# Seven-product (Strassen-Winograd) quarter scheme: new product order, in-place weight sums, sums carried in PSUM, and a new slot choice for raw weight tiles

A Trainium2 kernel in Tile, reviewed for correctness before it was run.

## The reference

~~~python
import math
import jax, jax.numpy as jnp
from jax import lax
import numpy as np
D_MODEL = 2048
BATCH = 1
SEQ = 256
DEPTH = 1
HEAD_DIM = 128
ATTN_Q_HEADS = 16
ATTN_KV_HEADS = 4
ATTN_GROUP = ATTN_Q_HEADS // ATTN_KV_HEADS
IDX_HEADS = 16
IDX_DIM = 64
TOPK_MAX = 256
Q_BLOCK = 128
RET_HEADS = 8
RET_QK_DIM = 128
RET_V_DIM = 256
RET_CHUNK = 128
ROPE_BASE = 10000.0
D_FF = 4 * D_MODEL
EPS = 1e-6
ATTN_W = ATTN_Q_HEADS * HEAD_DIM
KV_W = ATTN_KV_HEADS * HEAD_DIM
IDX_Q_W = IDX_HEADS * IDX_DIM
RET_QK_W = RET_HEADS * RET_QK_DIM
RET_V_W = RET_HEADS * RET_V_DIM
IN_SPLITS = (ATTN_W, KV_W, KV_W, IDX_Q_W, IDX_DIM, IDX_HEADS,
             RET_QK_W, RET_QK_W, RET_V_W, RET_V_W, D_MODEL, D_MODEL)
D_IN = ATTN_W + 2 * KV_W + IDX_Q_W + IDX_DIM + IDX_HEADS + 2 * RET_QK_W + 2 * RET_V_W + 2 * D_MODEL
kernel_name = "hybrid_dsa_retention_gated_block"
def split_offsets():
    return np.cumsum(np.array(IN_SPLITS))[:-1].tolist()
def rms_norm(x, g):
    xf = x.astype(jnp.float32)
    r = lax.rsqrt(jnp.mean(xf * xf, axis=-1, keepdims=True) + EPS)
    return (xf * r).astype(x.dtype) * g
def rotary_tables(S, dtype):
    pos = jnp.arange(S, dtype=jnp.float32)
    inv_freq = ROPE_BASE ** (-jnp.arange(0, RET_QK_DIM, 2, dtype=jnp.float32) / RET_QK_DIM)
    ang = pos[:, None] * inv_freq[None, :]
    return jnp.cos(ang)[:, None, :].astype(dtype), jnp.sin(ang)[:, None, :].astype(dtype)
def rotate(x, cos, sin):
    x1, x2 = jnp.split(x, 2, axis=-1)
    return jnp.concatenate([x1 * cos - x2 * sin, x2 * cos + x1 * sin], axis=-1)
def dsa_attention(q, k, v, iq, ik, iw, topk):
    B, S = q.shape[0], q.shape[1]
    n_blocks = S // Q_BLOCK
    scale = HEAD_DIM ** -0.5
    kpos = jnp.arange(S)
    gather = jax.vmap(lambda t, i: t[i])
    def block(i):
        start = i * Q_BLOCK
        qb = lax.dynamic_slice_in_dim(q, start, Q_BLOCK, axis=1)
        iqb = lax.dynamic_slice_in_dim(iq, start, Q_BLOCK, axis=1)
        iwb = lax.dynamic_slice_in_dim(iw, start, Q_BLOCK, axis=1)
        qpos = start + jnp.arange(Q_BLOCK)
        logits = jnp.einsum('bqhd,bsd->bqhs', iqb, ik)
        score = jnp.einsum('bqh,bqhs->bqs', iwb, jax.nn.relu(logits)).astype(jnp.float32)
        causal = kpos[None, :] <= qpos[:, None]
        score = jnp.where(causal[None], score, -jnp.inf)
        _, idx = lax.top_k(score, topk)
        valid = idx <= qpos[None, :, None]
        kg = gather(k, idx)
        vg = gather(v, idx)
        qg = qb.reshape(B, Q_BLOCK, ATTN_KV_HEADS, ATTN_GROUP, HEAD_DIM)
        s = jnp.einsum('bqgrd,bqkgd->bqgrk', qg, kg).astype(jnp.float32) * scale
        s = jnp.where(valid[:, :, None, None, :], s, -jnp.inf)
        p = jax.nn.softmax(s, axis=-1).astype(v.dtype)
        o = jnp.einsum('bqgrk,bqkgd->bqgrd', p, vg)
        return o.reshape(B, Q_BLOCK, ATTN_W)
    out = lax.map(block, jnp.arange(n_blocks))
    return jnp.moveaxis(out, 0, 1).reshape(B, S, ATTN_W)
def retention_chunkwise(q, k, v, log_gamma):
    B, S, H, Dk = q.shape
    Dv = v.shape[-1]
    C = RET_CHUNK
    n = S // C
    dt = v.dtype
    def chunks(t):
        return t.reshape(B, n, C, H, t.shape[-1]).transpose(0, 1, 3, 2, 4)
    qc, kc, vc = chunks(q), chunks(k), chunks(v)
    pos = jnp.arange(C, dtype=jnp.float32)
    lg = log_gamma.astype(jnp.float32)
    diff = pos[:, None] - pos[None, :]
    decay = jnp.where(diff[None] >= 0, jnp.exp(lg[:, None, None] * jnp.maximum(diff, 0.0)[None]), 0.0)
    xi = jnp.exp(lg[:, None] * (pos[None, :] + 1.0))
    zeta = jnp.exp(lg[:, None] * (C - 1.0 - pos[None, :]))
    chunk_decay = jnp.exp(lg * C).astype(dt)
    inner = jnp.einsum('bnhid,bnhjd->bnhij', qc, kc) * decay.astype(dt)
    inner = jnp.einsum('bnhij,bnhje->bnhie', inner, vc)
    upd = jnp.einsum('bnhjd,bnhje->bnhde', kc * zeta[..., None].astype(dt), vc)
    def step(R, u):
        return u + chunk_decay[:, None, None] * R, R
    R0 = jnp.zeros((B, H, Dk, Dv), dt)
    _, R_prev = lax.scan(step, R0, jnp.moveaxis(upd, 1, 0))
    R_prev = jnp.moveaxis(R_prev, 0, 1)
    cross = jnp.einsum('bnhid,bnhde->bnhie', qc, R_prev) * xi[..., None].astype(dt)
    out = inner + cross
    return out.transpose(0, 1, 3, 2, 4).reshape(B, S, H, Dv)
def group_norm_heads(y, g, b):
    B, S = y.shape[0], y.shape[1]
    yf = y.astype(jnp.float32)
    mu = jnp.mean(yf, axis=-1, keepdims=True)
    var = jnp.mean(jnp.square(yf - mu), axis=-1, keepdims=True)
    yn = ((yf - mu) * lax.rsqrt(var + EPS)).astype(y.dtype)
    return yn.reshape(B, S, -1) * g + b
def setup_inputs(seed: int = 0) -> dict:
    key = jax.random.key(seed)
    ks = jax.random.split(key, 14)
    def w(k, shape, fan_in):
        return jax.random.normal(k, shape, jnp.float32) * fan_in ** -0.5
    def gain(k, shape):
        return 1.0 + 0.02 * jax.random.normal(k, shape, jnp.float32)
    return {
        "x": jax.random.normal(ks[0], (BATCH, SEQ, D_MODEL), jnp.float32),
        "ln1_g": gain(ks[1], (DEPTH, D_MODEL)),
        "w_in": w(ks[2], (DEPTH, D_MODEL, D_IN), D_MODEL),
        "q_norm_g": gain(ks[3], (DEPTH, HEAD_DIM)),
        "k_norm_g": gain(ks[4], (DEPTH, HEAD_DIM)),
        "ret_gn_g": gain(ks[5], (DEPTH, RET_V_W)),
        "ret_gn_b": 0.02 * jax.random.normal(ks[6], (DEPTH, RET_V_W), jnp.float32),
        "w_up_attn": w(ks[7], (DEPTH, ATTN_W, D_MODEL), ATTN_W),
        "w_up_ret": w(ks[8], (DEPTH, RET_V_W, D_MODEL), RET_V_W),
        "w_out": w(ks[9], (DEPTH, D_MODEL, D_MODEL), D_MODEL),
        "ln2_g": gain(ks[10], (DEPTH, D_MODEL)),
        "w_ff1": w(ks[11], (DEPTH, D_MODEL, D_FF), D_MODEL),
        "w_ff2": w(ks[12], (DEPTH, D_FF, D_MODEL), D_FF),
    }
def reference(x, ln1_g, w_in, q_norm_g, k_norm_g, ret_gn_g, ret_gn_b,
              w_up_attn, w_up_ret, w_out, ln2_g, w_ff1, w_ff2):
    B, S, _ = x.shape
    topk = min(TOPK_MAX, S // 4)
    cos, sin = rotary_tables(S, x.dtype)
    log_gamma = jnp.log(1.0 - jnp.exp2(-5.0 - jnp.arange(RET_HEADS, dtype=jnp.float32)))
    offsets = split_offsets()
    for l in range(DEPTH):
        h = rms_norm(x, ln1_g[l])
        proj = h @ w_in[l]
        aq, ak, av, iq, ik, iw, rq, rk, rv, rg, ga, gb = jnp.split(proj, offsets, axis=-1)
        aq = rms_norm(aq.reshape(B, S, ATTN_Q_HEADS, HEAD_DIM), q_norm_g[l])
        ak = rms_norm(ak.reshape(B, S, ATTN_KV_HEADS, HEAD_DIM), k_norm_g[l])
        av = av.reshape(B, S, ATTN_KV_HEADS, HEAD_DIM)
        iq = iq.reshape(B, S, IDX_HEADS, IDX_DIM)
        iw = iw * IDX_HEADS ** -0.5
        o_attn = dsa_attention(aq, ak, av, iq, ik, iw, topk)
        rq = rotate(rq.reshape(B, S, RET_HEADS, RET_QK_DIM), cos, sin)
        rk = rotate(rk.reshape(B, S, RET_HEADS, RET_QK_DIM), cos, sin) * RET_QK_DIM ** -0.5
        rv = rv.reshape(B, S, RET_HEADS, RET_V_DIM)
        y_ret = retention_chunkwise(rq, rk, rv, log_gamma)
        o_ret = jax.nn.silu(rg) * group_norm_heads(y_ret, ret_gn_g[l], ret_gn_b[l])
        merged = jax.nn.sigmoid(ga) * (o_attn @ w_up_attn[l]) + jax.nn.sigmoid(gb) * (o_ret @ w_up_ret[l])
        x = x + merged @ w_out[l]
        h2 = rms_norm(x, ln2_g[l])
        x = x + jnp.square(jax.nn.relu(h2 @ w_ff1[l])) @ w_ff2[l]
    return x
_drawn_inputs = setup_inputs
def setup_inputs(seed=0):
    import zlib
    import numpy as np
    out = dict(_drawn_inputs(seed))
    spreads = {}
    factors = {'ln1_g': 2.672,
     'q_norm_g': 8.0,
     'k_norm_g': 8.0,
     'ret_gn_g': 8.0,
     'ret_gn_b': 8.0,
     'ln2_g': 9.87}
    for name, (base, spread) in spreads.items():
        noise = np.random.default_rng([zlib.crc32(name.encode()), seed]).standard_normal(out[name].shape)
        drawn = base * np.exp(spread * noise) if base else spread * noise
        out[name] = __import__('jax').numpy.asarray(drawn.astype(out[name].dtype))
    for name, factor in factors.items():
        out[name] = (out[name] * factor).astype(out[name].dtype)
    return out
~~~

## The kernel before

This version passed the check below.

Parts that the change does not touch are left out, as marked.

~~~python
import math
from contextlib import ExitStack, nullcontext
import numpy as np
import concourse.bass as bass
import concourse.tile as tile
from concourse import mybir
from concourse._compat import with_exitstack
F32 = mybir.dt.float32
F32R = mybir.dt.float32r
I32 = mybir.dt.int32
U16 = mybir.dt.uint16
AF = mybir.ActivationFunctionType
ALU = mybir.AluOpType
AX = mybir.AxisListType
P = 128
D = 2048
S = 256
T = S // P
DK = D // P
BN = 512
HD = 128
NKV = 4
GRP = 4
IH = 16
ID = 64
RH = 8
RD = 128
RV = 256
DFF = 4 * D
KC, HC = 4, 2
FG = 8
NG = DFF // (FG * P)
TOPK = min(256, S // 4)
EPS = 1e-6
BIG = 1e30
GONE = -3e38
OFF_AQ, OFF_AK, OFF_AV, OFF_IQ = 0, 2048, 2560, 3072
OFF_RQ, OFF_RK, OFF_RV, OFF_RG, OFF_GA, OFF_GB = 4176, 5200, 6224, 8272, 10320, 12368
IN = 368
IW = 3 * IN
C_ID = 0
C_CM = 128
C_DEC = 256
C_END = 2304
def constants():
# ... lines 46 to 52 left out
    for h in range(RH):
        own, far = (np.exp((lg[h] * d).astype(np.float64)).astype(f) for d in (np.maximum(diff, 0), diff + f(P)))
        d = C_DEC + 2 * h * P
        c[:, d:d + P], c[:, d + P:d + 2 * P] = np.where(diff >= 0, own, f(0)), far
    inv = (10000.0 ** (-np.arange(0, RD, 2, dtype=np.float64) / RD)).astype(f)
    ang = (np.arange(S, dtype=f)[:, None] * inv[None, :]).astype(f).astype(np.float64)
# ... lines 59 to 66 left out
def stream():
# ... lines 68 to 75 left out
    cols("RK", OFF_RK, 2)
    for key, off in (("GA", OFF_GA), ("GB", OFF_GB)):
        for u in range(2):
            for q, (k0, i) in QUARTERS.items():
                b += [((q, (key, u), h), "w_in", k0 + h * KC, KC, off + (2 * u + i) * BN, BN) for h in range(HK // KC)]
    b += [(("UA", i), "w_up_attn", 0, DK, i * BN, BN) for i in range(4)]
    cols("RG", OFF_RG, 4)
# ... lines 83 to 86 left out
    for g in range(1, NG):
        for q, (k0, i) in QUARTERS.items():
            b += [((q, g, h), "w_ff1", k0 + h * KC, KC, g * FG * P + i * BN, BN) for h in range(HK // KC)]
    for g in range(NG):
        for i in range(D // BN):
            b += [(("F2", g, i, h), "w_ff2", g * FG + h * KC, KC, i * BN, BN) for h in F2_HALVES]
    return b
HK = DK // 2
QUARTERS = {"A": (0, 0), "B": (0, 1), "C": (HK, 1), "D": (HK, 0)}
X11, X12, X22, G5, G6, G3, G7, X21 = 0, 1, 2, 3, 4, 5, 6, 6
PRODUCTS = ((X11, "A"), (G5, "A"), (G7, "B"), (G3, "C"), (G6, "C"), (X12, "D"), (X22, "D"))
ORDER = (0, 1, 3, 2, 4, 5, 6)
SUMS = {3: ("A", "B", 0), 6: ("A", "B", 1), 9: ("B", "C", 0), 12: ("B", "C", 1),
        15: ("C", "A", 0), 18: ("C", "A", 1), 22: ("D", "C", 0), 25: ("D", "C", 1)}
TIED = {(("GA", 0), ("A", "B", 1)): 4, (("GA", 0), ("B", "C", 0)): 8, (("GA", 1), ("B", "C", 0)): 2, (("GA", 1), ("B", "C", 1)): 4,
        (1, ("A", "B", 1)): 4, (1, ("B", "C", 0)): 4, (1, ("C", "A", 0)): 4}
F2_HALVES = (1, 0)
F2_COLS = [(i, h) for h in F2_HALVES for i in range(2)] + [(i, h) for i in range(2, D // BN) for h in F2_HALVES]
def merged(g):
    f = iter([("F2", g - 1, i, h, s) for i, h in F2_COLS for s in range(KC // HC)])
    out = []
    for n, p in enumerate(ORDER):
        for h in range(HK // KC):
            out += [("Q", g, n, h, s) for s in range(KC // HC)]
            out.append(next(f))
        if p == 4:
            out.append(next(f))
    return out + list(f)
PAIR = (("UR", 0), ("UR", 1))
PARTS = ((0, 1), (2,), (3,))
F1_PARTS = ((1, (0, 1, 2)), (0, (0,)), (1, (3,)), (0, (1, 2, 3)))
BESIDE = {"GA": "UA", "GB": "RG"}
def beside(key, u):
    f = iter([((BESIDE[key], 2 * u + i), h, s) for i in (1, 0) for h in range(DK // KC) for s in range(KC // HC)])
    begin = (key, u) == ("GA", 0)
    out = [next(f) for _ in range(4 if begin else 0)]
    for n, p in enumerate(ORDER):
        for h in range(HK // KC):
            out += [("Q", (key, u), n, h, s) for s in range(KC // HC)]
            if not begin or 2 * n + h not in (0, 10, 13):
                out.append(next(f))
        if p == 4:
            out.append(next(f))
    return out + list(f)
@with_exitstack
def block_kernel(ctx, tc, cst, rot, xt, gains, w, x, ret_gn_g, ret_gn_b, out):
    nc = tc.nc
    x, out = x[0], out[0]
    cp = ctx.enter_context(tc.tile_pool(name="cp", bufs=1))
    wp = ctx.enter_context(tc.tile_pool(name="wp", bufs=1))
    rp = ctx.enter_context(tc.tile_pool(name="rp", bufs=1, side="right"))
    sp = ctx.enter_context(tc.tile_pool(name="sp", bufs=1, side="right"))
    px = ctx.enter_context(tc.tile_pool(name="px", bufs=1, side="right"))
    ap = [ctx.enter_context(tc.tile_pool(name="a0", bufs=1)), tc.alloc_tile_pool(name="a1", bufs=1, reuse_waits="tile")]
    ep = tc.alloc_tile_pool(name="ep", bufs=1, side="right", reuse_waits="tile")
    dp = ctx.enter_context(tc.tile_pool(name="dp", bufs=1, space=bass.MemoryType.DRAM))
    PS = {}
    def banks(**n):
        for pool in reversed(list(PS.values())):
            pool.release()
        PS.clear()
        for name, bufs in n.items():
            PS[name] = tc.alloc_tile_pool(name=name + str(len(uid)), bufs=bufs, space=bass.MemoryType.PSUM, reuse_waits="tile")
        uid.append(0)
    uid = [0]
    ONE = dict(pm=4, pt=2, pa=2)
    TWO = dict(pf=4, pq=3, pt=1)
    THREE = dict(pq=4, pf=4)
    banks(**ONE)
    W_NORM, W_SOFT, W_GN, W_CROSS, W_ROWS, W_LAST, W_QUERY, W_PROBS, W_INDEX = 3, 5, 7, 8, 7, 6, 5, 5, 5
    n_stg, n_mid, n_sm = 8, {"ep": 12, "e4": 20}, 24
    late = {"ep": ep, "stg": ep}
    n_stage = [0]
    def nm(s):
        uid[0] += 1
        return f"{s}_{uid[0]}"
    def stage(shape=(P, BN)):
        n_stage[0] += 1
        pool, bufs = (late["stg"], 2 if late["stg"] is not late.get("f2") else 4) if n_stage[0] % 4 == 0 and "stg" in late else (sp, n_stg - 2)
        return pool.tile(list(shape), F32, tag="stg", name=nm("stg"), bufs=bufs)
    def mid(shape, dtype=F32):
        return late["ep"].tile(list(shape), dtype, tag="mid", name=nm("mid"), bufs=n_mid[late["ep"].name])
    def small(w):
        return sp.tile([P, w], F32, tag="small", name=nm("small"), bufs=n_sm)
    def psum_t():
        return PS["pt"].tile([P, BN], F32, tag="pt", name=nm("pt"))
    def psum_a():
        return PS["pa"].tile([P, BN], F32, tag="pa", name=nm("pa"))
    def act_pair(slot):
        a = ap[slot].tile([P, DK, 2, S], F32R, tag="act", name=nm("act"))
        return a[:, :, 0, :], a[:, :, 1, :], a
    work = []
    def step():
        for g in list(work):
            if next(g, work) is work:
                work.remove(g)
# ... lines 183 to 185 left out
    gT = cp.tile([P, 2 * DK + 2], F32, name="gT")
# ... lines 187 to 189 left out
    xts = px.tile([P, DK, S], F32, tag="big2", name="xts")
    nc.scalar.dma_start(xts[:, :1, :], xt[:, :1, :])
    xsb = [stage() for _ in range(T * 4)]
    csb = cp.tile([P, C_DEC], F32, name="csb")
    ident = csb[:, C_ID:C_ID + P]
    cmk = csb[:, C_CM:C_CM + P]
    warm = cp.tile([P, P], F32, name="warm")
# ... lines 197 to 200 left out
    wout = small(8)
    nc.scalar.activation(wout, warm[:, :8], AF.Copy)
    nc.vector.memset(warm, 1.0)
    at, B, use, off = {}, {}, [], 0
    for key, name, _, nk, _, n in stream():
        B[key] = (nk, n)
        for h in range(nk // KC):
            at[key, h] = (w[off:off + KC * P * n].rearrange("(p c n) -> p c n", p=P, c=KC), n)
            if name != "w_ff2" and key[0] not in QUARTERS and key[0] not in BESIDE.values() and key not in PAIR and key[0] != "F1":
                use += [(z, h, s) for s in range(KC // HC) for z in {("AK", 0): (), ("I", 0): (("AK", 0), key)}.get(key, (key,))]
            off += KC * P * n
        if key == ("RG", 3):
# ... lines 213 to 220 left out
    def tile_of(item):
        if item[0] == "Q":
            return (PRODUCTS[ORDER[item[2]]][1], item[1], item[3]), 0
        if item[0] == "F2":
            return item[:4], 0
        return item[0], item[1]
    def sum_of(item):
        if item[0] == "Q":
            one = SUMS.get(4 * item[2] + 2 * item[3] + item[4])
            if one:
                return [((x, item[1], one[2]), 0) for x in one[:2]]
        return []
    loads, first_use = [], []
    for i, item in enumerate(use):
        for key in [tile_of(item)] + sum_of(item):
            if key not in loads[-64:]:
                loads.append(key)
                first_use.append(i)
    one, two = loads.index((("B", ("GA", 0), 1), 0)), loads.index((("UA", 1), 2))
    loads.insert(two, loads.pop(one))
    first_use.insert(two, min(first_use.pop(one), first_use[two]))
    assert one > two and len(loads) == len(set(loads)) == len(at)
    raws, parts, lows = {}, {}, []
    next_load, next_split, now, second_w, n_second = [0], [0], [0], [0], [0]
    quarter, fourth = {}, set()
    def ring(key):
        return key[0][0] in BESIDE.values() or (key[0][0] == "F2" and key[0][1] < NG - 1)
    LOAD_AHEAD, SPLIT_AHEAD = 8, 2
    HT = KC // HC
    XROWS = (3, 5, 6, 7)
    def load(i):
        key = loads[i]
        src, n = at[key]
        if ring(key):
            r = raws[key] = late["rawc"][:, second_w[0] % 2]
            second_w[0] += 1
        else:
            pool, tag, bufs = rp, "raw", 4
            if key[0][0] in QUARTERS:
                phase = type(key[0][1])
                quarter[phase] = quarter.get(phase, 0) + 1
                if (quarter[phase] - 1) % 6 >= 4:
                    pool, tag, bufs = late["f2"], "rawb", 2
            r = raws[key] = pool.tile([P, KC, BN], F32, tag=tag, name=nm("raw"), bufs=bufs)
        if i >= 2 * DK // KC:
            nc.sync.dma_start(r[:, :, :n], src)
        elif i % 2:
            (one, n0), k = at[loads[i - 1]], i // 2 * KC
            pieces = ((0, 1), (1, 1), (2, 2)) if i == 1 else ((0, 2), (2, 2))
            for c0, c in pieces:
                if k + c0:
                    nc.sync.dma_start(xts[:, k + c0:k + c0 + c, :], xt[:, k + c0:k + c0 + c, :])
                nc.sync.dma_start(raws[loads[i - 1]][:, c0:c0 + c, :n0], one[:, c0:c0 + c, :])
                if c0 + c > 1:
                    b0 = c0 // 2 * 2
                    nc.sync.dma_start(r[:, b0:c0 + c, :n], src[:, b0:c0 + c, :])
        if i in XROWS:
            for j, z in list(enumerate(xsb))[XROWS.index(i) * 2:][:2]:
                nc.sync.dma_start(z, x[j // 4 * P:(j // 4 + 1) * P, j % 4 * BN:(j % 4 + 1) * BN])
    def split(i):
        item = use[i]
        key, h = tile_of(item), item[-1]
        raw, n = raws[key], at[key][1]
        if sum_of(item):
            one, two = (raws[z] for z in sum_of(item))
            behind = TIED.get((item[1], SUMS[4 * item[2] + 2 * item[3] + item[4]]))
            with tc.issue_after(lows[-behind]) if behind else nullcontext():
                nc.vector.tensor_tensor(one, one, two, op=ALU.add)
        pool, bufs = wp, 3
        if i % 4 == 3 and "f1" in late and (late["f1_to"] is None or i < late["f1_to"]):
            pool, bufs = late["f1"], 1
            fourth.add(i)
        hi = pool.tile([P, HC, BN], F32R, tag="whi", name=nm("whi"), bufs=bufs)
        lo = pool.tile([P, HC, BN], F32R, tag="wlo", name=nm("wlo"), bufs=bufs)
        for c0, nk in ((0, 1), (1, 1)) if i < 4 else ((0, HC),):
            src = raw[:, h * HC + c0:h * HC + c0 + nk, :n]
            a, b = hi[:, c0:c0 + nk, :n], lo[:, c0:c0 + nk, :n]
            late["split"] = nc.scalar.activation(a, src, AF.Copy).ins
            lows.append(nc.vector.tensor_tensor(b, src, a.bitcast(F32), op=ALU.subtract).ins)
        parts[i] = (hi, lo)
    def room(i):
        return not ring(loads[i]) or second_w[0] - n_second[0] // HT < 2
    def depth(i):
        j = i + (3 - i) % 4
        return SPLIT_AHEAD + (j in fourth or (j == i + 3 and "f1" in late and (late["f1_to"] is None or j < late["f1_to"])))
    def ahead(i):
        for _ in range(2):
            while next_load[0] < len(loads) and first_use[next_load[0]] <= i + LOAD_AHEAD and room(next_load[0]):
                load(next_load[0])
                next_load[0] += 1
            while next_split[0] < min(len(use), i + depth(i) + 1):
                n_second[0] += ring(tile_of(use[next_split[0]]))
                split(next_split[0])
# ... lines 314 to 320 left out
    def run_block(key, act, before=None, ps=None, k0=0, k1=None):
        nk, n = B[key]
        ps = ps or [PS["pm"].tile([P, BN], F32, tag="pm", name=nm("pm")) for _ in range(T)]
# ... lines 324 to 330 left out
        return [p[:, :n] for p in ps]
    def products(ps, ws, xs, first, last, skip=False):
        hi, lo = ws
        for p, (h, l) in zip(ps, xs):
# ... lines 335 to 394 left out
    psK, psI = ([PS["pm"].tile([P, BN], F32, tag="pm", name=nm("pm")) for _ in range(T)] for _ in range(2))
# ... lines 396 to 400 left out
    r1 = cp.tile([P, T], F32, name="r1")
    nc.vector.tensor_copy(r1, rsqrt(ss, T, 1.0 / D))
    rows = [r1[:, t:t + 1] for t in range(T)]
    rho = cp.tile([P, 1], F32, name="rho")
    nc.vector.reciprocal(rho, rows[0])
    nc.vector.tensor_tensor(rho, rho, rows[1], op=ALU.mult)
    def evict(dst, ps, t, func=AF.Copy):
        nc.scalar.activation(dst, ps, func, scale=rows[t])
    def evicted(ps, t):
# ... lines 410 to 436 left out
    kT = ep.tile([P, NKV, S], F32, tag="kT", name="kT")
    vv = px.tile([P, 2, T, NKV * HD], F32R, tag="big2", name="vv")
    gqk = cp.tile([P, 1], F32, name="gqk")
# ... lines 440 to 446 left out
    def key_tile(t, a):
        for _ in range(2 * t):
            yield
        halves = ep.tile([P, BN], F32, tag="halves", name=nm("halves"), bufs=2)
# ... lines 451 to 453 left out
    iqs = ep.tile([P, T, IW], F32, tag="big", name="iqs")
    turned_iq = set()
    def index_tile(t, half):
        for _ in range(t if half else 4 + 2 * t):
            yield
        if "iqT" not in late:
            late["ik2"] = mid([P, T, 2, ID])
            late["iqT"] = ep.tile([P, IH // 2, S], F32, tag="a1", name="iqT")
# ... lines 462 to 472 left out
    def indexer():
        ik2, iqT = late["ik2"], late["iqT"]
        iw = cp.tile([P, T, IH], F32, name="iw")
# ... lines 476 to 527 left out
        for t in range(T):
            n = (t + 1) * P
            m = ep.tile([P, n], F32, tag=f"mb{t}", name=f"mb{t}")
# ... lines 531 to 535 left out
        keys = late["keys"] = ep.tile([P, 2, NKV, S], F32R, tag="a1", name="keys")
# ... lines 537 to 557 left out
    def attend_tile(j, t, qT, r):
# ... lines 559 to 591 left out
        if by_dma:
            halves = ep.tile([P, BN], F32, tag="halves", name=nm("halves"), bufs=2)
# ... lines 594 to 612 left out
    for j in range(NKV):
        ps = run_block(("AQ", j), of(hT))
        r = cp.tile([P, GRP * T], F32, name=nm("r"))
# ... lines 616 to 620 left out
    rqkd = dp.tile([P, 2, 2, T, BN], F32, name="rqkd")
    mgd, sgbd, sgd = (dp.tile([P, T, D], F32, name=z) for z in ("mgd", "sgbd", "sgd"))
    late["n_rot"] = late["scaled"] = 0
    def rotated(a, t, which, i):
# ... lines 625 to 643 left out
        if not last:
            halves = e2.tile([P, BN], F32, tag="halves", name=nm("halves"), bufs=2)
        yield from turned(b, halves, W_CROSS if which == 0 else 6)
        nc.gpsimd.dma_start(rqkd[:, which, i, t], halves)
    def forms_h():
# ... lines 649 to 653 left out
        X2 = late["X2"] = gp.tile([P, 2, HK, P], F32, tag="g3", name="X2")
        def whole(d, t, half):
            hi, lo = (hT[a][:, half * HK:half * HK + HK, t * P:(t + 1) * P].bitcast(F32) for a in range(2))
            nc.vector.tensor_tensor(d, hi, lo, op=ALU.add)
        def put(g, d, a, b):
            nc.vector.tensor_tensor(d, a, b, op=ALU.subtract)
            nc.scalar.activation(g[0], d, AF.Copy)
# ... lines 661 to 673 left out
        for _ in range(2):
            yield
        yield from put([G[:, 2, a] for a in range(2)], tmp, X2[:, 0], X1)
        yield from put([G[:, 0, a] for a in range(2)], tmp, X2[:, 0], X2[:, 1])
        yield from put([G[:, 1, a] for a in range(2)], X1, X1, tmp)
        whole(tmp, 0, 1)
        for _ in range(2):
# ... lines 681 to 683 left out
        late["G3"] = gp.tile([P, 2, HK, P], F32R, tag="g3", name="G3")
        yield from put([late["G3"][:, a] for a in range(2)], tmp, tmp, X1)
        late["forms"] = True
    def scaled(b):
# ... lines 688 to 690 left out
        hi, lo = (hT[a][:, 4 * b:4 * b + 4, P:] for a in range(2))
        nc.scalar.activation(hi, z, AF.Copy)
        nc.vector.tensor_tensor(lo, z, hi.bitcast(F32), op=ALU.subtract)
    for which, key in ((0, "RQ"), (1, "RK")):
        for i in range(2):
            last = (which, i) == (1, 0)
            ps = run_block((key, i), of(hT), before=(lambda k: scaled(k // 4 - 1) if k in (4, 8, 12) else None) if last else None)
            if which == i == 0:
                drain()
                ep.release()
                gp = tc.alloc_tile_pool(name="gp", bufs=1, reuse_waits="tile")
                spare = [gp.tile([P, HC, BN], F32R, tag=z, name="spare_" + z) for z in ("whi", "wlo")]
                G = gp.tile([P, 3, 2, HK, P], F32R, name="G")
                late["stg"] = e2 = tc.alloc_tile_pool(name="e2", bufs=1, side="right", reuse_waits="tile")
                del late["stg"]
                ratio = e2.tile([P, P], F32, name="ratio")
                X1, tmp = (e2.tile([P, HK, P], F32, name=nm("X1")) for _ in range(2))
                late["rtab"] = e2.tile([P, 2, T, 2, RD], F32, name="rtab")
                late["rawc"] = px.tile([P, 2, KC, BN], F32, tag="big2", name="rawc")
# ... lines 710 to 720 left out
    acc = {}
    def form_h(f, k):
        if f == G3:
            return tuple(late["G3"][:, a, k, :] for a in range(2))
        if f >= G5:
            f -= f > G3
            return tuple(G[:, f - G5, a, k, :] for a in range(2))
        t, k0 = {X11: (0, 0), X12: (0, HK), X22: (1, HK)}[f]
        return tuple(hT[a][:, k0 + k, t * P:(t + 1) * P] for a in range(2))
    def first(item, b, e, form, put):
        _, g, n, h, s = item
        p = ORDER[n]
        ws = weights(item)
        step()
        own = (p, h, s) in [(0, 0, 0), (1, 0, 0), (2, 0, 0), (6, 0, 0)]
        to = {3: 1, 4: 2, 5: 0}.get(p, p)
        if own:
            b[p] = PS["pq"].tile([P, BN], F32, tag="pq", name=nm("pq"))
        for c in range(HC):
            products([b[to]], (ws[0][:, c], ws[1][:, c]), [form(PRODUCTS[p][0], h * KC + s * HC + c)], own and c == 0,
                     (h, s, c) == (HK // KC - 1, HT - 1, HC - 1), True)
        if (h, s) != (HK // KC - 1, HT - 1):
            return
        add = lambda d, a, c, op=ALU.add: nc.vector.tensor_tensor(d, a, c, op=op)
        if p in (0, 1, 2):
            e[p] = stage()
            nc.scalar.activation(e[p], b[p], AF.Copy)
        elif p == 4:
            e["u"] = stage()
            add(e["u"], b[2], e[0], ALU.subtract)
            add(e[2], e["u"], e[2], ALU.subtract)
            add(e[2], b[1], e[2])
            add(e[1], e["u"], e[1])
            put(((0, 1), e[2], e[2]), ((1, 1), e[1], e[1]))
        elif p == 5:
            put(((0, 0), e[0], b[0]))
        elif p == 6:
            add(e["u"], b[6], e["u"], ALU.subtract)
            put(((1, 0), e["u"], e["u"]))
    def branch(item, act):
        (_, i), h, s = item
        ws = weights(item)
        step()
        if (h, s) == (0, 0):
            acc[i] = [PS["pf"].tile([P, BN], F32, tag="pf", name=nm("pf")) for _ in range(T)]
        for c in range(HC):
            k = h * KC + s * HC + c
            products(acc[i], (ws[0][:, c], ws[1][:, c]), [act(k, t) for t in range(T)], k == 0, k == DK - 1)
    def gated(u, done, ready):
        for t, i in list(ready):
            if done[i] == DK // HC:
                z = ready.pop((t, i))
                with tc.issue_after(lows[-1]):
                    nc.vector.tensor_tensor(z, acc[2 * u + i][t], z, op=ALU.mult)
                nc.gpsimd.dma_start(mgd[:, t, (2 * u + i) * BN:(2 * u + i + 1) * BN], z)
    def silu(i):
        for t in range(T):
            z = stage()
            evict(z, acc[i][t], t, AF.Sigmoid)
            nc.vector.scalar_tensor_tensor(z, acc[i][t], rows[t], z, op0=ALU.mult, op1=ALU.mult)
            nc.gpsimd.dma_start(sgd[:, t, i * BN:(i + 1) * BN], z)
    for gate, u in ((z, u) for z in BESIDE for u in range(2)):
        b, e, ready, done = {}, {}, {}, [0, 0]
        def put(*ys):
            for (t, i), z, src in ys:
                evict(z, src, t, AF.Sigmoid)
                if gate == "GA":
                    ready[t, i] = z
                else:
                    nc.gpsimd.dma_start(sgbd[:, t, (2 * u + i) * BN:(2 * u + i + 1) * BN], z)
        for item in beside(gate, u):
            if item[0] == "Q":
                if "f2" not in late:
                    while late["n_rot"] < T or "forms" not in late:
                        step()
                    e2.release()
                    late["f2"] = e3 = tc.alloc_tile_pool(name="e3", bufs=1, side="right", reuse_waits="tile")
                first(item, b, e, form_h, put)
            else:
                branch(item, of(oT if gate == "GA" else hT))
                i = item[0][1] - 2 * u
                done[i] += 1
                if gate == "GB" and done[i] == DK // HC:
                    silu(item[0][1])
            gated(u, done, ready)
        assert not ready
    drain()
    for z in ("f1", "f2", "f1_to"):
        del late[z]
    e3.release()
# ... lines 811 to 813 left out
    late["ep"] = late["stg"] = e4 = tc.alloc_tile_pool(name="e4", bufs=1, side="right", reuse_waits="tile")
    rqT = e4.tile([P, RH, S], F32, tag="rqT", name="rqT")
    rk = px.tile([P, RH * (S + 2 * P)], F32, tag="big2", name="rk")
    rkT = rk[:, :RH * S].rearrange("p (h s) -> p h s", h=RH)
    dec = rk[:, RH * S:].rearrange("p (h z i) -> p h z i", h=RH, z=2)
    def decayed(j, am):
# ... lines 820 to 827 left out
        for t, ps in enumerate(psA):
            w = T - t
            z = stage()[:, :2 * w * P]
            four = lambda y: y.rearrange("p (a z i) -> p a z i", a=2, z=w)
            nc.vector.tensor_tensor(four(z), four(ps[:, :2 * w * P]), dec[:, h0:h0 + 2, :w], op=ALU.mult)
            split_pair(am[t], z)
    def retain(j, gb, rv, sg, am):
# ... lines 835 to 837 left out
        for t in range(T):
            psy = psum_a()
            for a in range(2):
                c = slice(a * RV, (a + 1) * RV)
                for u in range(t + 1):
                    m = slice((a * (T - u) + t - u) * P, (a * (T - u) + t - u + 1) * P)
                    products([psy[:, c]], [v[:, c] for v in rv[u]], [[z[:, m] for z in am[u]]], u == 0, u == t)
            y = stage()
            nc.scalar.activation(y, psy, AF.Copy)
            ys.append(y)
            yield
        yield from normed(j, ys, gb, sg)
    def halves(shape):
        return e4.tile(list(shape), F32, tag="halves", name=nm("halves"), bufs=2)
# ... lines 852 to 875 left out
    for j in range(4):
# ... lines 877 to 897 left out
        for t in range(T):
            v = [mid([P, BN], F32R) for _ in range(2)]
            evict(v[0], ps[t], t)
            nc.vector.scalar_tensor_tensor(v[1], ps[t], rows[t], v[0].bitcast(F32), op0=ALU.mult, op1=ALU.subtract)
            rv.append(v)
        work.append(retain(j, gb, rv, sg, am))
    mT = act_pair(0)
    pair = {}
    def kept(shape):
        return sp.tile(list(shape), F32, tag="stg", name=nm("stg"), bufs=n_stg - 2)
# ... lines 908 to 913 left out
    for part in PARTS[:-1]:
        for _, i in PAIR:
            if len(pair) == 1:
                sgb = px.tile([P, T, D], F32, tag="big2", name="sgb")
                mss = [gates(z) for z in range(2)]
            pair[i] = run_block(("UR", i), of(rT), ps=pair.get(i), k0=part[0] * KC, k1=(part[-1] + 1) * KC)
    drain()
    tails = []
    for i in range(4):
        ms = mss[i] if i in pair else gates(i)
        ps = run_block(("UR", i), of(rT), ps=pair.get(i), k0=PARTS[-1][0] * KC if i in pair else 0)
        for t, m in enumerate(ms):
            g = sgb[:, t, i * BN:(i + 1) * BN]
            nc.vector.tensor_tensor(g, ps[t], g, op=ALU.mult)
            nc.vector.tensor_tensor(m, m, g, op=ALU.add)
            if i < 3:
                work.append(turn_in(mT, 4 * i, t, m, mid, 2 + 2 * t))
# ... lines 931 to 933 left out
    x2 = px.tile([P, T, D], F32, tag="big2", name="x2")
# ... lines 935 to 938 left out
    ap[1].release()
    work.extend(tails)
    late["f1_to"] = None
    late["f1"] = ctx.enter_context(tc.tile_pool(name="f1", bufs=1, reuse_waits="tile"))
    late["f2"] = ctx.enter_context(tc.tile_pool(name="f2", bufs=1, side="right", reuse_waits="tile"))
    late["stg"] = late["f2"]
    sums = dp.tile([P, T, D], F32, name="sums")
    ss2 = cp.tile([P, T * 4], F32, name="ss2")
    xf = late["f1"].tile([P, 2, len(PRODUCTS), HK, P], F32R, tag="xf", name="xf")
    xr = [late["f2"].tile([P, T, HK, P], F32, tag="rawb", name=nm("xr"), bufs=2) for _ in range(2)]
    def both(i, src, n=1, cols=slice(None)):
        hi, lo = (xf[:, a, i:i + n, cols, :] for a in range(2))
        nc.scalar.activation(hi, src, AF.Copy)
        nc.vector.tensor_tensor(lo, src, hi.bitcast(F32), op=ALU.subtract)
    crossed = [0] * 4
    def cross(i, t):
        for _ in range((2 if i < 3 else 1) + t):
            yield
        half, c0 = divmod(4 * i, HK)
        yield from turned(x2[:, t, i * BN:(i + 1) * BN], stage(), W_ROWS, dst=xr[half][:, t, c0:c0 + 4, :].rearrange("p c s -> p (c s)"))
        crossed[i] += 1
    def scaled_rows(i):
        half, c0 = divmod(4 * i, HK)
        while crossed[i] < T or "across" not in late:
            yield
        for k in range(4):
            z = xr[half][:, :, c0 + k, :]
            nc.vector.scalar_tensor_tensor(z, z, g2[:, 4 * i + k:4 * i + k + 1], late["across"], op0=ALU.mult, op1=ALU.mult)
    def next_norm(i):
        yield from scaled_rows(i)
        yield
        half, c0 = divmod(4 * i, HK)
        for t in range(T):
            both(((X11, X21), (X12, X22))[half][t], xr[half][:, t:t + 1, c0:c0 + 4, :], 1, slice(c0, c0 + 4))
    def forms():
        late["rawc"] = px.tile([P, 2, KC, BN], F32, tag="big2", name="rawc")
        ga, gb = (late["rawc"][:, j].rearrange("p c n -> p (c n)").rearrange("p (a k s) -> p a k s", a=2, k=HK) for j in range(2))
        sub = lambda d, a, b: nc.vector.tensor_tensor(d, a, b, op=ALU.subtract)
        sub(ga[:, 0], xr[0][:, 1], xr[1][:, 1])
        both(G5, ga[:, 0:1])
        for _ in range(5):
            yield
        sub(gb[:, 0], xr[0][:, 0], ga[:, 0])
        both(G6, gb[:, 0:1])
        for _ in range(5):
            yield
        sub(gb[:, 1], xr[1][:, 0], gb[:, 0])
        both(G3, gb[:, 1:2])
        for _ in range(5):
            yield
        sub(xr[0][:, 1], xr[0][:, 1], xr[0][:, 0])
        late["g7"] = xr[0][:, 1:2]
    def spread_rs():
        diag = stage((P, S))
        for t in range(T):
            nc.vector.tensor_scalar(diag[:, t * P:(t + 1) * P], ident, rs[:, t:t + 1], None, op0=ALU.mult)
        for _ in range(3):
            yield
        ps, across = psum_t(), stage((P, S))
        nc.tensor.matmul(ps[:, :S], warm, diag, start=True, stop=True)
        nc.scalar.activation(across, ps[:, :S], AF.Copy)
        late["across"] = across.rearrange("p (t s) -> p t s", t=T)
    for i in range(4):
        ps = run_block(("O", i), of(mT))
        for t in range(T):
            z = x2[:, t, i * BN:(i + 1) * BN]
            nc.vector.tensor_tensor(z, ps[t], z, op=ALU.add)
            junk = stage()
            nc.scalar.activation(junk, z, AF.Square, accum_out=ss2[:, 4 * t + i:4 * t + i + 1])
# ... lines 1008 to 1010 left out
        if i == 2:
            ss = small(T)
            nc.vector.tensor_reduce(ss, ss2.rearrange("p (t i) -> p t i", t=T)[:, :, :3], axis=AX.X, op=ALU.add)
            rs = cp.tile([P, T], F32, name="rs")
# ... lines 1015 to 1020 left out
    q2 = cp.tile([P, T], F32, name="q2")
# ... lines 1022 to 1033 left out
    def squared(y, src):
        nc.scalar.activation(y, src, AF.Relu)
        nc.scalar.activation(y, y, AF.Square)
        return y
    def put(*new):
        for (t, i), z, src in new:
            ys[t, i] = squared(z, src)
        for (t, i), _, _ in new:
            hidden(g, t, i)
    def form(f, k):
        return tuple(xf[:, a, f, k, :] for a in range(2))
    def hidden(g, t, i):
        act, y = [z[:, g % 2 * FG:] for z in hid[:2]], ys.pop((t, i))
        wait, room, land = (1 + 2 * t, spread if g or not i else stage, 7 if g or i else 4 + t)
        if g and not i:
            wait, land = {1: ((7, 6), (2, 7)), NG - 1: ((3, 4), (0, 2))}.get(g, ((4, 9), (1, 8)))[t]
        work.append(turn_in(act, 4 * i, t, y, room, wait, land, g > 0))
    def spread(shape):
        return late["f2"].tile(list(shape), F32, tag="stg", name=nm("halves"), bufs=4)
# ... lines 1053 to 1066 left out
    del late["stg"]
    banks(**TWO)
    acc = {}
    final = []
    def last_block(ws, h, s):
        g, i = NG - 1, D // BN - 1
        final.append((ws, h * KC + s * HC))
        ends = [(0, slice(0, BN), final[-1:])]
        if len(final) == FG // HC:
            ends += [(1, c, final) for c in (slice(0, BN // 2), slice(BN // 2, BN))]
        for t, cols, items in ends:
            ps, z = (z[t][:, cols] for z in (acc[i], acc["x", i]))
            if cols.start:
                ps = PS["pq"].tile([P, BN], F32, tag="pq", name=nm("pq"))[:, cols]
            for w2, k0 in items:
                for c in range(HC):
                    n = [k for _, k in final].index(k0) * HC + c
                    products([ps], (w2[0][:, c, cols], w2[1][:, c, cols]), [of(hid)(g % 2 * FG + k0 + c, t)], n == 0, n == FG - 1)
            if len(final) == FG // HC:
                nc.vector.scalar_tensor_tensor(z, ps, q2[:, t:t + 1], z, op0=ALU.mult, op1=ALU.add)
                nc.scalar.dma_start(out[t * P:(t + 1) * P, i * BN:(i + 1) * BN][:, cols], z)
    def second(item):
        _, g, i, h, s = item
        ws = weights(item)
        step()
        if (h, s) == (F2_HALVES[0], 0):
            acc[i] = [PS["pf"].tile([P, BN], F32, tag="pf", name=nm("pf")) for _ in range(T)]
            if g == NG - 1:
                acc["x", i] = [stage() for _ in range(T)]
                for t in range(T):
                    nc.sync.dma_start(acc["x", i][t], sums[:, t, i * BN:(i + 1) * BN])
        ps = acc[i]
        if (g, i) == (NG - 1, D // BN - 1):
            last_block(ws, h, s)
            return
        for c in range(HC):
            k = h * KC + s * HC + c
            products(ps, (ws[0][:, c], ws[1][:, c]), [of(hid)(g % 2 * FG + k, t) for t in range(T)],
                     (h, s, c) == (F2_HALVES[0], 0, 0), (h, s, c) == (F2_HALVES[-1], HT - 1, HC - 1))
        if (h, s) == (F2_HALVES[-1], HT - 1):
            for t in range(T):
                if g < NG - 1:
                    z = spread((P, BN))
                    nc.scalar.activation(z, ps[t], AF.Copy, scale=q2[:, t:t + 1])
                    nc.gpsimd.dma_start(sums[:, t, i * BN:(i + 1) * BN], z, accum_op=ALU.add)
                else:
                    z = acc["x", i][t]
                    nc.vector.scalar_tensor_tensor(z, ps[t], q2[:, t:t + 1], z, op0=ALU.mult, op1=ALU.add)
                    nc.scalar.dma_start(out[t * P:(t + 1) * P, i * BN:(i + 1) * BN], z)
    for t in range(T):
        hidden(0, t, 0)
    for g in range(1, NG):
        b, e = {}, {}
        for item in merged(g):
            if item[0] == "F2":
                second(item)
            else:
                first(item, b, e, form, put)
    while now[0] < len(use):
        second(use[now[0]])
    banks()
_INS = ["x", "ret_gn_g", "ret_gn_b"]
_OUTS = [((1, S, D), "float32")]
def kernel(**inputs):
    import concourse.bacc as _bacc
    from concourse.bass_utils import run_bass_kernel_spmd as _run
    nc = _bacc.Bacc("TRN2", target_bir_lowering=False, num_devices=1)
# ... lines 1134 to 1137 left out
    for _, name, k0, nk, c0, n in stream():
        a = np.asarray(inputs[name])[0, k0 * P:(k0 + nk) * P, c0:c0 + n]
        tiles.append(a.reshape(nk // KC, KC, P, n).transpose(0, 2, 1, 3).ravel())
    named = list(zip(("cst", "rot"), constants()))
    named += [("xt", xt), ("gains", np.concatenate(cols, 1)), ("w", np.concatenate(tiles))]
    named += [(n, inputs[n]) for n in _INS]
    for name, a in named:
        a = np.ascontiguousarray(a)
        arrays[f"in_{name}_dram"] = a
        args.append(nc.dram_tensor(f"in_{name}_dram", a.shape, mybir.dt.from_np(a.dtype), kind="ExternalInput").ap())
    for i, (shape, dtype) in enumerate(_OUTS):
        dt = mybir.dt.from_np(np.dtype(dtype))
        args.append(nc.dram_tensor(f"out_{i}_dram", shape, dt, kind="ExternalOutput").ap())
# ... lines 1151 to 1156 left out
~~~

## The change

The gate and first feed-forward matmuls use seven quarter products in place of eight. The change reorders them so that partial results stay in PSUM: P1-P0 is written into a bank, P4 is added by the PE, the bank is copied to a second one, and P3 and P2 finish the two right-hand outputs there. That removes most of the vector additions. The running weight sum moves into tile A, and each raw tile takes the slot whose last use comes earliest.

~~~diff
--- before.py
+++ after.py
@@ -94,13 +94,12 @@
 HK = DK // 2
 QUARTERS = {"A": (0, 0), "B": (0, 1), "C": (HK, 1), "D": (HK, 0)}
 X11, X12, X22, G5, G6, G3, G7, X21 = 0, 1, 2, 3, 4, 5, 6, 6
 PRODUCTS = ((X11, "A"), (G5, "A"), (G7, "B"), (G3, "C"), (G6, "C"), (X12, "D"), (X22, "D"))
-ORDER = (0, 1, 3, 2, 4, 5, 6)
-SUMS = {3: ("A", "B", 0), 6: ("A", "B", 1), 9: ("B", "C", 0), 12: ("B", "C", 1),
-        15: ("C", "A", 0), 18: ("C", "A", 1), 22: ("D", "C", 0), 25: ("D", "C", 1)}
-TIED = {(("GA", 0), ("A", "B", 1)): 4, (("GA", 0), ("B", "C", 0)): 8, (("GA", 1), ("B", "C", 0)): 2, (("GA", 1), ("B", "C", 1)): 4,
-        (1, ("A", "B", 1)): 4, (1, ("B", "C", 0)): 4, (1, ("C", "A", 0)): 4}
+ORDER = (0, 1, 4, 3, 2, 5, 6)
+SUMS = {3: ("A", "B", 0), 6: ("A", "B", 1), 8: ("A", "C", 0), 10: ("A", "C", 1),
+        15: ("B", "C", 0), 18: ("B", "C", 1), 22: ("D", "A", 0), 25: ("D", "A", 1)}
+TIED = {(("GA", 0), ("A", "B", 1)): 4, (1, ("A", "B", 1)): 4}
 F2_HALVES = (1, 0)
 F2_COLS = [(i, h) for h in F2_HALVES for i in range(2)] + [(i, h) for i in range(2, D // BN) for h in F2_HALVES]
 def merged(g):
     f = iter([("F2", g - 1, i, h, s) for i, h in F2_COLS for s in range(KC // HC)])
@@ -108,9 +107,9 @@
     for n, p in enumerate(ORDER):
         for h in range(HK // KC):
             out += [("Q", g, n, h, s) for s in range(KC // HC)]
             out.append(next(f))
-        if p == 4:
+        if p in (1, 4):
             out.append(next(f))
     return out + list(f)
 PAIR = (("UR", 0), ("UR", 1))
 PARTS = ((0, 1), (2,), (3,))
@@ -124,9 +123,9 @@
         for h in range(HK // KC):
             out += [("Q", (key, u), n, h, s) for s in range(KC // HC)]
             if not begin or 2 * n + h not in (0, 10, 13):
                 out.append(next(f))
-        if p == 4:
+        if p == 1 or (p == 4 and not begin):
             out.append(next(f))
     return out + list(f)
 @with_exitstack
 def block_kernel(ctx, tc, cst, rot, xt, gains, w, x, ret_gn_g, ret_gn_b, out):
@@ -149,9 +148,9 @@
             PS[name] = tc.alloc_tile_pool(name=name + str(len(uid)), bufs=bufs, space=bass.MemoryType.PSUM, reuse_waits="tile")
         uid.append(0)
     uid = [0]
     ONE = dict(pm=4, pt=2, pa=2)
-    TWO = dict(pf=4, pq=3, pt=1)
+    TWO = dict(pf=4, pq=4)
     THREE = dict(pq=4, pf=4)
     banks(**ONE)
     W_NORM, W_SOFT, W_GN, W_CROSS, W_ROWS, W_LAST, W_QUERY, W_PROBS, W_INDEX = 3, 5, 7, 8, 7, 6, 5, 5, 5
     n_stg, n_mid, n_sm = 8, {"ep": 12, "e4": 20}, 24
@@ -229,11 +228,12 @@
             one = SUMS.get(4 * item[2] + 2 * item[3] + item[4])
             if one:
                 return [((x, item[1], one[2]), 0) for x in one[:2]]
         return []
-    loads, first_use = [], []
+    loads, first_use, last_use = [], [], {}
     for i, item in enumerate(use):
         for key in [tile_of(item)] + sum_of(item):
+            last_use[key] = i
             if key not in loads[-64:]:
                 loads.append(key)
                 first_use.append(i)
     one, two = loads.index((("B", ("GA", 0), 1), 0)), loads.index((("UA", 1), 2))
@@ -241,9 +241,9 @@
     first_use.insert(two, min(first_use.pop(one), first_use[two]))
     assert one > two and len(loads) == len(set(loads)) == len(at)
     raws, parts, lows = {}, {}, []
     next_load, next_split, now, second_w, n_second = [0], [0], [0], [0], [0]
-    quarter, fourth = {}, set()
+    slots, fourth = [-1] * 6, set()
     def ring(key):
         return key[0][0] in BESIDE.values() or (key[0][0] == "F2" and key[0][1] < NG - 1)
     LOAD_AHEAD, SPLIT_AHEAD = 8, 2
     HT = KC // HC
@@ -254,15 +254,13 @@
         if ring(key):
             r = raws[key] = late["rawc"][:, second_w[0] % 2]
             second_w[0] += 1
         else:
-            pool, tag, bufs = rp, "raw", 4
-            if key[0][0] in QUARTERS:
-                phase = type(key[0][1])
-                quarter[phase] = quarter.get(phase, 0) + 1
-                if (quarter[phase] - 1) % 6 >= 4:
-                    pool, tag, bufs = late["f2"], "rawb", 2
-            r = raws[key] = pool.tile([P, KC, BN], F32, tag=tag, name=nm("raw"), bufs=bufs)
+            own = list(range(4)) + ([4, 5] if key[0][0] in QUARTERS and "f2" in late else [])
+            j = min(own, key=lambda z: slots[z])
+            slots[j] = last_use[key]
+            pool, tag = (rp, f"raw{j}") if j < 4 else (late["f2"], f"rawb{j}")
+            r = raws[key] = pool.tile([P, KC, BN], F32, tag=tag, name=nm("raw"), bufs=1)
         if i >= 2 * DK // KC:
             nc.sync.dma_start(r[:, :, :n], src)
         elif i % 2:
             (one, n0), k = at[loads[i - 1]], i // 2 * KC
@@ -726,38 +724,37 @@
             f -= f > G3
             return tuple(G[:, f - G5, a, k, :] for a in range(2))
         t, k0 = {X11: (0, 0), X12: (0, HK), X22: (1, HK)}[f]
         return tuple(hT[a][:, k0 + k, t * P:(t + 1) * P] for a in range(2))
-    def first(item, b, e, form, put):
+    def first(item, b, form, put):
         _, g, n, h, s = item
         p = ORDER[n]
         ws = weights(item)
         step()
-        own = (p, h, s) in [(0, 0, 0), (1, 0, 0), (2, 0, 0), (6, 0, 0)]
-        to = {3: 1, 4: 2, 5: 0}.get(p, p)
+        bank = {0: "a", 5: "a", 1: "g", 6: "g", 4: "c", 3: "c", 2: "d"}[p]
+        own = p in (0, 1) and (h, s) == (0, 0)
         if own:
-            b[p] = PS["pq"].tile([P, BN], F32, tag="pq", name=nm("pq"))
+            b[bank] = PS["pq"].tile([P, BN], F32, tag="pq", name=nm("pq"))
         for c in range(HC):
-            products([b[to]], (ws[0][:, c], ws[1][:, c]), [form(PRODUCTS[p][0], h * KC + s * HC + c)], own and c == 0,
+            products([b[bank]], (ws[0][:, c], ws[1][:, c]), [form(PRODUCTS[p][0], h * KC + s * HC + c)], own and c == 0,
                      (h, s, c) == (HK // KC - 1, HT - 1, HC - 1), True)
         if (h, s) != (HK // KC - 1, HT - 1):
             return
-        add = lambda d, a, c, op=ALU.add: nc.vector.tensor_tensor(d, a, c, op=op)
-        if p in (0, 1, 2):
-            e[p] = stage()
-            nc.scalar.activation(e[p], b[p], AF.Copy)
+        if p in (0, 2):
+            b[p] = stage()
+            nc.scalar.activation(b[p], b[bank], AF.Copy)
+        if p == 1:
+            b["c"] = PS["pq"].tile([P, BN], F32, tag="pq", name=nm("pq"))
+            nc.vector.tensor_tensor(b["c"], b["g"], b[0], op=ALU.subtract)
         elif p == 4:
-            e["u"] = stage()
-            add(e["u"], b[2], e[0], ALU.subtract)
-            add(e[2], e["u"], e[2], ALU.subtract)
-            add(e[2], b[1], e[2])
-            add(e[1], e["u"], e[1])
-            put(((0, 1), e[2], e[2]), ((1, 1), e[1], e[1]))
-        elif p == 5:
-            put(((0, 0), e[0], b[0]))
+            b["d"] = PS["pq"].tile([P, BN], F32, tag="pq", name=nm("pq"))
+            nc.scalar.activation(b["d"], b["c"], AF.Copy)
         elif p == 6:
-            add(e["u"], b[6], e["u"], ALU.subtract)
-            put(((1, 0), e["u"], e["u"]))
+            z = b[2]
+            nc.vector.tensor_tensor(z, b["g"], z, op=ALU.subtract)
+            put(((1, 0), z, z))
+        elif p:
+            put(({3: (0, 1), 2: (1, 1), 5: (0, 0)}[p], stage(), b[bank]))
     def branch(item, act):
         (_, i), h, s = item
         ws = weights(item)
         step()
@@ -779,9 +776,9 @@
             evict(z, acc[i][t], t, AF.Sigmoid)
             nc.vector.scalar_tensor_tensor(z, acc[i][t], rows[t], z, op0=ALU.mult, op1=ALU.mult)
             nc.gpsimd.dma_start(sgd[:, t, i * BN:(i + 1) * BN], z)
     for gate, u in ((z, u) for z in BESIDE for u in range(2)):
-        b, e, ready, done = {}, {}, {}, [0, 0]
+        b, ready, done = {}, {}, [0, 0]
         def put(*ys):
             for (t, i), z, src in ys:
                 evict(z, src, t, AF.Sigmoid)
                 if gate == "GA":
@@ -794,9 +791,9 @@
                     while late["n_rot"] < T or "forms" not in late:
                         step()
                     e2.release()
                     late["f2"] = e3 = tc.alloc_tile_pool(name="e3", bufs=1, side="right", reuse_waits="tile")
-                first(item, b, e, form_h, put)
+                first(item, b, form_h, put)
             else:
                 branch(item, of(oT if gate == "GA" else hT))
                 i = item[0][1] - 2 * u
                 done[i] += 1
@@ -944,9 +941,9 @@
     late["stg"] = late["f2"]
     sums = dp.tile([P, T, D], F32, name="sums")
     ss2 = cp.tile([P, T * 4], F32, name="ss2")
     xf = late["f1"].tile([P, 2, len(PRODUCTS), HK, P], F32R, tag="xf", name="xf")
-    xr = [late["f2"].tile([P, T, HK, P], F32, tag="rawb", name=nm("xr"), bufs=2) for _ in range(2)]
+    xr = [late["f2"].tile([P, T, HK, P], F32, tag=f"rawb{j}", name=nm("xr"), bufs=1) for j in (4, 5)]
     def both(i, src, n=1, cols=slice(None)):
         hi, lo = (xf[:, a, i:i + n, cols, :] for a in range(2))
         nc.scalar.activation(hi, src, AF.Copy)
         nc.vector.tensor_tensor(lo, src, hi.bitcast(F32), op=ALU.subtract)
@@ -1115,14 +1112,14 @@
                     nc.scalar.dma_start(out[t * P:(t + 1) * P, i * BN:(i + 1) * BN], z)
     for t in range(T):
         hidden(0, t, 0)
     for g in range(1, NG):
-        b, e = {}, {}
+        b = {}
         for item in merged(g):
             if item[0] == "F2":
                 second(item)
             else:
-                first(item, b, e, form, put)
+                first(item, b, form, put)
     while now[0] < len(use):
         second(use[now[0]])
     banks()
 _INS = ["x", "ret_gn_g", "ret_gn_b"]
~~~

## The check

The check is the build for the chip, then a run in the instruction-level simulator with its race detector on. The run must end, and the outputs must be finite and agree with the reference within bounds. The ways it can end:

A. it passes
B. a data race: two accesses to the same memory (SBUF, PSUM or DRAM) that nothing orders, a PSUM bank conflict among them
C. a semaphore race: a wait that different increments can meet, or an increment or clear that is not ordered with a wait and can change what the wait sees
D. deadlock or hang: instructions wait on each other for ever, whether the build finds the cycle, the simulator stops, or the run times out
E. NaN or inf turns up in an output or on the way
F. wrong values: finite, but they differ from the reference by more than the check allows
G. a read of memory that was never written or still holds another tile's data, or an access out of bounds
H. the build refuses the kernel: no space, an operand or instruction that the hardware rules do not allow, or a check of the builder such as low-precision accumulation
I. the chip stops the program with an error

## The review, before the run

**Algebra of the products (highest risk).** The forms are unchanged: G5 = X21-X22, G6 = X11-X21+X22, G3 = X12-G6, G7 = X21-X11. `PRODUCTS` is also unchanged and still holds `(G6, "C")` for p=4.

The old order ran p=4 at n=4, after `15: ("C", "A", 0), 18: ("C", "A", 1)`. Tile C then held A+B+C, so P4 = G6(A+B+C).

The new `ORDER = (0, 1, 4, 3, 2, 5, 6)` runs p=4 at n=2, items 8 to 11. Its sums are `8: ("A", "C", 0), 10: ("A", "C", 1)`. In `split`, `tensor_tensor(one, one, two, op=ALU.add)` writes the first name, so A becomes A+B+C and C stays original.

`tile_of` still returns `PRODUCTS[ORDER[item[2]]][1]`, which is "C" for n=2. The splits therefore feed original C, and P4 = G6·C.

Consequences:
- Y01 = P1-P0+P4+P3 = G5(A+B) - X11·A + (G6+G3)C = G5(A+B) - X11·A + X12·C. The required value is X11·B + X12·C, so G6(A+B) is missing.
- Y11 comes from the copy of bank c plus P2 and lacks the same term.
- Y10 = (P1+P6) - Y11 gains it with the opposite sign. P6 is right, because `22: ("D", "A", 0)` adds the full sum.
- Only Y00 = P0+P5 is right.

The missing term is as large as the outputs. It reaches GA, GB and every `w_ff1` group from g=1. The values stay finite. With `(G6, "A")` all four outputs would check.

**Other sums.** A0 and A1 change only after their earlier splits (items 0-3, then 4-7). B0 and B1 take C at 15 and 18, before or at their first p=2 split. D0 and D1 take A at 22 and 25, after their own p=5 splits (items 20-21 and 22-23). These are safe.

**PSUM seeds.** `b["c"]` and `b["d"]` are written first by VectorE or ScalarE, then by matmuls with start false. The Trainium skill's page "PSUM — Partial Sum Buffer" says such writes do not change the written bits, and a matmul adds only where a bit is already set.
- In `THREE`, if pools are placed in order, pq reuses the pm banks. Their last users were full 512-column groups, so the bits are set.
- In `TWO`, pf comes first, so pq falls on the old pt and pa banks. `retain` starts two 256-column groups in one pa bank, and the second start clears the first half's bits. The first c or d there could lose its seed in columns 0-255. This is a second possible source of wrong values at g=1.

**PSUM operands and slots.** The subtraction has one PSUM input and one SBUF input, in fp32. Each group opens four pq tiles against four slots; c and d retire before a and g. Tile orders the reads of c before P3's writes. No bank race is visible.

**Missing pt in `TWO`.** The visible `psum_t()` call in `spread_rs` runs before `banks(**TWO)`. `THREE` already has no pt while `rotated` work runs. A use in omitted lines would be a build error; this is unlikely.

**Raw slots.** Six tiles are live at most: A0, A1, B0, B1, C0, C1. D0 replaces C0 (last use 15) and D1 replaces B0 (17), both before their first uses at 20 and 22. Before "f2" exists only A0, A1, B0 and B1 can be loaded, into four slots. For g=1, A0 and A1 may wait on `xr`, but no `xr` access depends on them. No cycle was found, and total space is unchanged.

**Iterator counts.** `merged` takes 14+2 = 16 items. `beside` takes 4+11+1 = 16 at the beginning and 14+2 = 16 otherwise. `ready` empties in each pass.

**Least trusted:** `PRODUCTS[4]` against the new `SUMS`.

A 2%, B 1%, C 1%, D 3%, E 1%, F 86%, G 1%, H 4%, I 1%

Forecast: F.

## The result

The version gave wrong values.

~~~text
output 0 (1, 256, 2048): relative error 2.798e+00 (under 2e-2 is asked for); farthest at (0, 251, 622): -2052.95849609375 for -161.88612365722656
~~~

## Why

**The fault.** The change moved the product p=4 forward and moved the running weight sum from tile C to tile A. It did not change which tile p=4 reads. `PRODUCTS` is an unchanged line of the diff and still holds `(G6, "C")`.

**Before.** `ORDER = (0, 1, 3, 2, 4, 5, 6)` put p=4 at n=4, items 16 to 19. The entries `15: ("C", "A", 0), 18: ("C", "A", 1)` made each half of C equal to A+B+C before p=4 split it, because `nc.vector.tensor_tensor(one, one, two, op=ALU.add)` writes the first name. P4 was G6(A+B+C).

**After.** `ORDER = (0, 1, 4, 3, 2, 5, 6)` puts p=4 at n=2, items 8 to 11. The sums there are `8: ("A", "C", 0), 10: ("A", "C", 1)`, so A becomes A+B+C and C keeps its loaded values. `tile_of` returns `PRODUCTS[ORDER[item[2]]][1]`, which is "C". `split` therefore performs the sum into A and then splits plain C. P4 is G6·C and lacks G6(A+B).

**Where it goes.** With G5 = X21-X22, G6 = X11-G5, G3 = X12-G6 and G7 = X21-X11:

- Y01 = P1-P0+P4+P3 comes out G6(A+B) too small.
- Y11 = P1-P0+P4+P2 comes out G6(A+B) too small.
- Y10 = P1+P6-Y11 comes out G6(A+B) too large.
- Y00 = P0+P5 is right.

Three of the four blocks are wrong in every gate pass and in every `w_ff1` group from g=1 on.

**The size of the error.** Treat the blocks as independent with unit variance. Each correct output then has variance 2. The wrong Y01 and Y10 have 6 and the wrong Y11 has 10. After the squared ReLU the mean squares grow by 9, 9 and 25 times, so an error of a few times the reference is expected. The reported 2.798e+00 fits. This is a hand estimate; the definition of the relative error is not shown. The farthest point, row 251, lies in the second row tile, where both column halves of the product outputs are wrong.

**Repair.** None is shown. The smallest is to make entry 4 of `PRODUCTS` `(G6, "A")` (not run). P4 is then G6(A+B+C), all four identities hold, and the early sums into A at items 8 and 10 get the reader they are placed for. Load order and `last_use` do not change. The halves C0 and C1 are still first named at items 8 and 10, through `sum_of`, and last used at 15 and 18. A is last used at 22 and 25.

The slot choice by `last_use`, the shorter `TIED`, the `rawb{j}` tags and the extra `next(f)` steps have nothing to do with this arithmetic.

**Not settled.** Banks c and d are seeded by VectorE or ScalarE, and then take matmuls that do not start a group. A seed survives only where the written bit is already set. Under `TWO = dict(pf=4, pq=4)` the first c and d of g=1 may land on banks whose earlier users left some bits clear. That depends on pool placement and on lines left out. The run does not separate such a loss from the missing term, so the one-word repair is not proven sufficient.

## On a chip

The fault would do the same harm on a chip: the program multiplies the wrong weight tile, and the wrong finite numbers follow with no error raised. This rests on the code alone. A lost PSUM seed, if there is one, would be silent too, as the Trainium skill's page "PSUM — Partial Sum Buffer" says: a matmul that does not start a group overwrites engine-written data whose bit is clear, and the chip does not guard these rules.

## The review in hindsight

The review was right in letter and cause. The deciding step was to follow tile contents item by item: it took the item numbers of p=4 from the new `ORDER`, read from `split` that the first name is the one written, and read from `tile_of` that p=4 still takes "C". It then carried P4 = G6·C into all four outputs and named the correcting entry.

One statement was firmer than the printed code allows. It says of the pm banks that "Their last users were full 512-column groups, so the bits are set". That assumes how the pools are placed and which tile last used each bank. The last pm users printed before the gates are the RQ and RK blocks, which fits the statement. The line that builds `THREE` and any pm users in the lines left out are not printed, and pm tiles can also hold narrower blocks, through `return [p[:, :n] for p in ps]`, so the statement could not be confirmed. The review did hedge the placement, and the forecast did not depend on it.

## What to carry to other kernels

When a schedule of products over tiles updated in place is reordered, write down what each tile holds at each step and recompute every output symbolically. Check the table that names the operands together with the table that names the updates: moving the running sum to another tile must move every reader of that sum. A sum placed just before a product that does not read its result is a warning sign. A PSUM bank seeded by VectorE or ScalarE with anything but 0 needs its own check of the written bits, since those engines never set them.
